# A change to a kernel

A Trainium2 kernel in Tile. Each change is traced through the code before it is run; then its result is given, and at the end why.

## The inputs

From the reference program:

~~~python
D_MODEL = 1024
BATCH = 1
SEQ = 256
DEPTH = 2
CHUNK = 64
HEAD_DIM = 64
D_POOL = D_MODEL // 4
POOL_WINDOWS = (2, 4, 8, 16)
N_POOL_GROUPS = len(POOL_WINDOWS)
POOL_GROUP = D_POOL // N_POOL_GROUPS
D_CHUNK = 3 * D_MODEL // 8
N_CHUNK_HEADS = D_CHUNK // HEAD_DIM
LEFT_CHUNKS = 8
BAND = (LEFT_CHUNKS + 1) * CHUNK
REL_CLIP = 128
D_SB = D_MODEL - D_POOL - D_CHUNK
N_SB_HEADS = D_SB // HEAD_DIM
SB_BLOCK = 128
D_IN = D_POOL + 3 * D_CHUNK + 3 * D_SB
D_FF = ((8 * D_MODEL // 3 + 127) // 128) * 128
N_EXPERTS = 8
TOP_K = 2
D_FF_EXPERT = D_FF
N_DENSE = (DEPTH + 1) // 2
N_MOE = DEPTH // 2
ALPHA = (2.0 * DEPTH) ** 0.25
BETA = (8.0 * DEPTH) ** -0.25
LN_EPS = 1e-5
RMS_EPS = 1e-6
NEG_INF = -1e30
GRID_W = 64
BLOCK = 128
NA_HEADS = 8
NA_ROW_K = 8
NA_COL_K = 16
SW_Q_HEADS = 8
SW_KV_HEADS = 2
SW_WINDOW = 128
DIFF_HEADS = 4
N_BRANCH = 3
BRANCH_W = 512
D_FF_2 = 2816
ROPE_THETA = 10000.0
EPS = 1e-6
NEG = -1e30
A_W = NA_HEADS * HEAD_DIM
B_QW = SW_Q_HEADS * HEAD_DIM
def setup_inputs(seed=0):
    out = dict(first_inputs(seed))
    for name, value in second_inputs(seed + 1).items():
        if name != "x":
            out[name + "_2"] = value
    return out
def setup_inputs(seed=0):
    import zlib
    import numpy as np
    out = dict(_drawn_inputs(seed))
    spreads = {}
    factors = {'pool_scale': 3.155, 'sw_sink_2': 8.0, 'diff_lambda_k1_2': 4.998, 'ffn2_post_g_2': 2.706}
    for name, (base, spread) in spreads.items():
        noise = np.random.default_rng([zlib.crc32(name.encode()), seed]).standard_normal(out[name].shape)
        drawn = base * np.exp(spread * noise) if base else spread * noise
        out[name] = __import__('jax').numpy.asarray(drawn.astype(out[name].dtype))
    for name, factor in factors.items():
        out[name] = (out[name] * factor).astype(out[name].dtype)
    return out
~~~

## The kernel

This version passes the check below. Parts that the changes do not touch are left out, as marked.

~~~python
import math
from contextlib import ExitStack
import numpy as np
import concourse.bass as bass
import concourse.tile as tile
from concourse import bass_utils, mybir
F32 = mybir.dt.float32
F32R = mybir.dt.float32r
BF16 = mybir.dt.bfloat16
I32 = mybir.dt.int32
AF = mybir.ActivationFunctionType
ALU = mybir.AluOpType
AX = mybir.AxisListType
PSUM = bass.MemoryType.PSUM
P = 128
D = 1024
S = 256
FF = 2816
NT = S // P
NK = D // P
NCH = FF // 256
NE = 8
DEPTH = 2
ALPHA = (2.0 * DEPTH) ** 0.25
# ... lines 25 to 27 left out
SLAB = 2048
POOL_WINDOWS = (2, 4, 8, 16)
def plan_columns(name, l, cols):
    return [("cols", name, l, tuple(cols), kq) for kq in range(2)]
def plan_rows(name, idx, n, base=0):
    return [("rows", name, idx, base + 256 * j) for j in range(n)]
def plan_ffn(names, idx):
    out = []
    def up(c):
        return [("up", names, idx, c, kq) for kq in range(2)]
    def down(c):
        return plan_rows(names[-1], idx, 1, 256 * c)
    out += up(0) + up(1)
    for c in range(2, NCH):
        out += down(c - 2) + up(c)
    out += down(NCH - 2) + down(NCH - 1)
# ... lines 44 to 54 left out
def stream_plan():
    plan = []
    for l in range(DEPTH):
        for ch in B1_CHUNKS:
            plan += plan_columns("w_in", l, ch)
        for j in range(4):
            plan.append(("rowpair", "w_out", l, B1_OUT_ROWS[2 * j], B1_OUT_ROWS[2 * j + 1]))
        if l % 2 == 0:
            plan += plan_ffn(("ffn_wg", "ffn_wu", "ffn_wd"), (l // 2,))
        else:
            for e in range(NE):
                plan += plan_ffn(("moe_wg", "moe_wu", "moe_wd"), (l // 2, e))
    for l in range(DEPTH):
        plan += plan_ffn(("ffn1_w_gu_2", "ffn1_w_down_2"), (l,))
        for c in range(3):
            plan += plan_columns("w_in_2", l, [(A0 + 512 * c, A0 + 512 * c + 512)])
        plan += plan_columns("w_in_2", l, [(B0, B0 + 512)])
        plan.append(("half", "w_in_2", l, B0 + 512))
# ... lines 73 to 82 stand in the diff
def lay_slab(item, inp, out):
    kind = item[0]
    if kind == "cols":
        _, name, l, cols, kq = item
        o = out.reshape(P, 4, 512)
        w = inp[name][l][512 * kq : 512 * kq + 512].reshape(4, P, -1)
        at = 0
        for a, b in cols:
            o[:, :, at : at + b - a] = w[:, :, a:b].transpose(1, 0, 2)
            at += b - a
    elif kind == "half":
        _, name, l, a = item
        w = inp[name][l][:, a : a + 256].reshape(8, P, 256)
        out.reshape(P, 8, 256)[:] = w.transpose(1, 0, 2)
    elif kind == "quad":
        _, name, idx, a = item
        w = inp[name][idx][:, a : a + 512].reshape(4, P, 512)
        out.reshape(P, 4, 512)[:] = w.transpose(1, 0, 2)
    elif kind == "up":
        _, names, idx, c, kq = item
# ... lines 103 to 109 left out
        r = slice(512 * kq, 512 * kq + 512)
        o[:, :, :256] = g[r].reshape(4, P, 256).transpose(1, 0, 2)
        o[:, :, 256:] = u[r].reshape(4, P, 256).transpose(1, 0, 2)
    elif kind == "rows":
        _, name, idx, r = item
        w = inp[name][idx][r : r + 256].reshape(2, P, 1024)
        out.reshape(P, 2, 1024)[:] = w.transpose(1, 0, 2)
    else:
        _, name, l, r0, r1 = item
        o = out.reshape(P, 2, 1024)
        o[:, 0] = inp[name][l][r0 : r0 + P]
# ... lines 121 to 127 stand in the diff
    f = np.float32
    c = np.zeros((P, CW), f)
    i = np.arange(P)
    c[:, C_IDENT : C_IDENT + P] = np.eye(P, dtype=f)
    c[:, C_IOTA : C_IOTA + P] = i[None, :]
    c[:, C_NTRI : C_NTRI + P] = -(i[:, None] >= i[None, :]).astype(f)
# ... lines 134 to 140 stand in the diff
    cos, sin = np.cos(ang.astype(np.float64)), np.sin(ang.astype(np.float64))
    sin[:, :32] *= -1.0
    for t in range(NT):
        r = slice(t * P, t * P + P)
        c[:, C_COS + 64 * t : C_COS + 64 * t + 64] = cos[r].astype(f)
        c[:, C_SIN + 64 * t : C_SIN + 64 * t + 64] = sin[r].astype(f)
    m = np.zeros((P, MW), f)
    for o in (0, 256):
        m[:, M_SB + o : M_SB + o + P] = np.where(i[:, None] < i[None, :], 0.0, -BIG)
        m[:, M_CH + o : M_CH + o + P] = np.where(i[None, :] // 64 <= i[:, None] // 64, 0.0, -BIG)
    col = i % 64
    j = np.arange(512) % 64
    start = np.clip(col - 8, 0, 48)
    ok = (j[None, :] >= start[:, None]) & (j[None, :] < start[:, None] + 16)
    m[:, M_A : M_A + 512] = np.where(ok, 0.0, -BIG)
    k = np.arange(256)
    for t in range(NT):
        ok = np.abs(i[:, None] + P * t - k[None, :]) <= 128
        m[:, M_B + 256 * t : M_B + 256 * t + 256] = np.where(ok, 0.0, -BIG)
    pool = np.zeros((P, 4, 384), f)
    tt = np.arange(S)
    for g, w in enumerate(POOL_WINDOWS):
        mt = np.zeros((S, S))
# ... lines 164 to 171 left out
class Vectors:
    def __init__(self):
        self.at, self.n = {}, 0
    def add(self, key, size):
        self.at[key] = self.n
# ... lines 177 to 190 left out
REL_W = 384
RPB_W = 128
class Program:
# ... lines 194 to 202 left out
        self.ps = pool("ps", 1, space=PSUM)
        self.gp = pool("gains", 4)
        self.sp = pool("small", 3)
        self.next_raw = self.next_split = self.freed = 0
        self.raw, self.slabs = {}, {}
        self.bg, self.begun, self.credit, self.every, self.width = [], set(), 0, 12, 2
        self.uid = 0
        self.setup()
    def nm(self, s):
        self.uid += 1
        return f"{s}_{self.uid}"
    def psum(self, tag, bufs, shape=(P, 512), dt=F32):
        return self.ps.tile(list(shape), dt, tag=tag, name=self.nm(tag), bufs=bufs)
    def mmp(self):
        return self.psum("mm", 2)
    def trp(self):
        return self.psum("tr", 2)
    def accp(self):
        return self.psum("acc", 4)
    def small(self, w, tag=None):
        if tag:
            return self.tp.tile([P, w], F32, tag=tag, name=self.nm("s"), bufs=1)
        return self.sp.tile([P, w], F32, tag=f"s{w}", name=self.nm("s"), bufs=8)
    def more(self, upto_split):
        nc = self.nc
        n = len(PLAN)
        while self.next_split < min(n, upto_split):
            i = self.next_split
            self.load(i + self.RAW)
            raw = self.raw.pop(i)
            hi = self.wp.tile([P, SLAB], F32R, tag="hi", name=f"hi_{i}")
            lo = self.wp.tile([P, SLAB], F32R, tag="lo", name=f"lo_{i}")
# ... lines 235 to 240 left out
    def load(self, upto):
        while self.next_raw < min(len(PLAN), upto):
            i = self.next_raw
            raw = self.rawp.tile([P, SLAB], F32, tag="raw", name=f"raw_{i}")
# ... lines 245 to 255 left out
    def free(self, upto):
        for i in range(self.freed, upto):
            self.slabs.pop(i)
        self.freed = upto
        self.more(upto + self.RING)
# ... lines 261 to 280 left out
    def finish(self, gens):
        while any(g in self.bg for g in gens):
            self.step()
    def setup(self):
        nc, cp = self.nc, self.cp
        self.ident = cp.tile([P, P], F32, name="ident")
        nc.scalar.dma_start(out=self.ident, in_=self.a["consts"][:, C_IDENT : C_IDENT + P])
        self.x = [cp.tile([P, D], F32, name=f"x{t}") for t in range(NT)]
# ... lines 289 to 294 left out
        self.xTh = cp.tile([P, NK, S], F32R, name="xTh")
        self.xTl = cp.tile([P, NK, S], F32R, name="xTl")
        self.xh = [self.xTh[:, :, t * P : t * P + P] for t in range(NT)]
        self.xl = [self.xTl[:, :, t * P : t * P + P] for t in range(NT)]
        self.iota = self.cst(C_IOTA, P)
        self.ones = self.cst(C_ONE, 1)
        cb = cp.tile([P, MW + 2 * P], BF16, name="constsb")
        for h in range(2):
            m = self.wide("masks")
            s = slice(h * (MW // 2), (h + 1) * (MW // 2))
            nc.sync.dma_start(out=m[:, : MW // 2], in_=self.a["masks"][:, s])
            nc.vector.tensor_copy(cb[:, s], m[:, : MW // 2])
        nc.vector.tensor_copy(cb[:, MW : MW + P], self.ident)
        nc.vector.tensor_copy(cb[:, MW + P :], self.cst(C_TRI, P))
        self.identb, self.trib = cb[:, MW : MW + P], cb[:, MW + P :]
        self.mask = {k: cb[:, o : o + w] for k, o, w in (("s", M_SB, 384), ("c", M_CH, 384), ("a", M_A, 512), ("b", M_B, 512))}
        self.negones = cp.tile([P, P], F32, name="negones")
        nc.gpsimd.memset(self.negones, -1.0)
        self.onesb = cp.tile([P, P], BF16, name="onesb")
        nc.gpsimd.memset(self.onesb, 1.0)
# ... lines 315 to 322 stand in the diff
        t = self.wide("g")
        self.bcast(t[:, :n], key, l, off, n)
        return t
    def bcast(self, out, key, l, off, n):
        v = self.a["vecs"]
        src = bass.AP(tensor=v.tensor, offset=self.vec.at[(key, l)] + off, ap=[[0, P], [1, n]])
        self.nc.gpsimd.dma_start(out=out, in_=src)
    def mm3(self, out, xh, xl, wh, wl, start, stop):
        mm = self.nc.tensor.matmul
        mm(out, lhsT=xh, rhs=wh, start=start, stop=False)
        mm(out, lhsT=xh, rhs=wl, start=False, stop=False)
        mm(out, lhsT=xl, rhs=wh, start=False, stop=stop)
    def project(self, out, xh, xl, slabs, width=512):
        per = SLAB // width
        k = 0
        n = per * len(slabs)
        for s in slabs:
            hi, lo = self.slabs[s]
            for j in range(per):
                c = slice(j * width, j * width + width)
                self.mm3(out, xh[:, k, :], xl[:, k, :], hi[:, c], lo[:, c], k == 0, k == n - 1)
                k += 1
                self.tick(3 * width / 512)
# ... lines 346 to 359 stand in the diff
        nc = self.nc
        x = self.x[t]
        st = self.small(12)
        for h in range(2):
            nc.vector.bn_stats(st[:, 6 * h : 6 * h + 6], x[:, 512 * h : 512 * h + 512])
        mv = self.small(2)
        nc.vector.bn_aggr(mv, st.rearrange("p (a b) -> p a b", a=2))
        ve = self.small(1)
        nc.vector.tensor_scalar(ve, mv[:, 1:2], LN_EPS, None, ALU.add)
        r = self.small(1)
        self.rpow(r, ve)
        for h in range(2):
            s = slice(512 * h, 512 * h + 512)
            nc.vector.scalar_tensor_tensor(x[:, s], x[:, s], mv[:, 0:1], g[:, s], ALU.subtract, ALU.mult)
        for h in range(2):
            s = slice(512 * h, 512 * h + 512)
            nc.vector.scalar_tensor_tensor(x[:, s], x[:, s], r, b[:, s], ALU.mult, ALU.add)
    def rms_scale(self, ss, n, eps, mul=1.0):
        w = ss.shape[-1]
        e = self.small(w)
        m = 1.0 / (mul * mul)
        self.nc.vector.tensor_scalar(e, ss, m / n, m * eps, ALU.mult, ALU.add)
# ... lines 382 to 384 left out
    def row_scale(self, halves):
# ... lines 386 to 388 left out
        self.nc.vector.tensor_scalar(e, ss[:, 0:1], ss[:, 1:2], D * RMS_EPS, ALU.add, ALU.add)
        self.rpow(r, e)
        return r
    def rms_pre(self, t, g):
        u = self.wide("u")
        cut = [slice(512 * h, 512 * h + 512) for h in range(2)]
        r = self.row_scale(lambda h: self.x[t][:, cut[h]])
        for s in cut:
            self.nc.vector.scalar_tensor_tensor(u[:, s], self.x[t][:, s], 32.0, g[:, s], ALU.mult, ALU.mult)
        for s in cut:
            self.nc.vector.tensor_scalar(u[:, s], u[:, s], r, None, ALU.mult)
        self.transpose_x(t, u, self.xh[t], self.xl[t])
# ... lines 401 to 410 left out
        ps = self.mmp()
        self.project(ps, xh, xl, slabs)
        return self.glu(ps, hh, hl)
    def glu(self, ps, hh, hl):
# ... lines 415 to 418 left out
        def turn():
            tr = self.trp()
# ... lines 421 to 424 left out
    def down_unit(self, banks, hh, hl, slab, first, last):
        hi, lo = self.slabs[slab]
# ... lines 427 to 430 left out
    def ffn(self, toks, xh, xl, names, idx, done, mid=None):
        acc, H, turns = {}, {}, []
        def up(c, t, s):
            H[c, t] = [self.tp.tile([P, 2, P], F32R, tag=f"h{v}", name=self.nm("h"), bufs=3 * len(toks)) for v in "hl"]
            turn = self.up_unit(xh[t], xl[t], s, *H[c, t])
            settle()
            turns.append(turn)
# ... lines 438 to 440 left out
        def down(c, t, s):
            if t not in acc:
                acc[t] = [self.accp() for _ in range(2)]
            self.down_unit(acc[t], *H.pop((c, t)), s, c == 0, c == NCH - 1)
            settle()
        def take_up(c):
            return [i for kq in range(2) for i in self.take(1, ("up", names, idx, c, kq))]
# ... lines 448 to 450 left out
        for t in toks:
            up(0, t, u0)
            up(1, t, u1)
        self.free(u1[-1] + 1)
        for c in range(2, NCH - 1):
            d = take_down(c - 2)
            for t in toks:
                down(c - 2, t, d)
            self.free(d + 1)
            u = take_up(c)
            for t in toks:
                up(c, t, u)
            self.free(u[-1] + 1)
            if mid:
                mid(c)
        c = NCH - 1
        d = take_down(c - 2)
        for t in toks:
            down(c - 2, t, d)
# ... lines 470 to 484 stand in the diff
        self.free(d2 + 1)
    def to_features(self, dst, src, n, scale=1.0):
        ps = self.trp()
        for k in range(n):
            self.nc.tensor.transpose(ps[:, k * P : k * P + P], src[:, k * P : k * P + P], self.ident)
        self.nc.scalar.mul(dst, ps[:, : n * P].rearrange("p (k t) -> p k t", k=n), scale)
    def hybrid(self, l):
        nc, tc = self.nc, self.tc
        mm = nc.tensor.matmul
        with tc.tile_pool(name=f"hyb{l}", bufs=1) as tp:
            self.tp = tp
            t_ = lambda w, tag, dt=F32, bufs=1: tp.tile([P] + list(w), dt, tag=tag, name=self.nm(tag), bufs=bufs)
# ... lines 497 to 500 left out
            src = bass.AP(tensor=self.a["rel"].tensor, offset=l * 6 * REL_W, ap=[[1, P], [REL_W, 6], [1, 256]])
            q.dma_start(out=rel, in_=src)
            poolm = []
            for j in range(2):
                g = self.wide("poolm")
                q.dma_start(out=g[:, :768], in_=self.a["poolm"][:, 768 * j : 768 * j + 768])
                poolm.append(g[:, :768].rearrange("p (g t) -> p g t", g=2))
# ... lines 508 to 512 left out
            up = t_([NT, 256], "upool")
# ... lines 514 to 548 left out
            def finish(g, j, o, col, pre=None):
                if j == 0:
                    sq[g] = self.wide("sq").rearrange("p (j t) -> p j t", j=4)
                if pre is None:
                    nc.scalar.activation(sq[g][:, j, :], o, AF.Square)
                    s = col
                else:
                    nc.scalar.activation(sq[g][:, j, :], o, AF.Square, scale=pre)
                    s = self.small(1)
                    nc.vector.tensor_tensor(s, col, pre, ALU.mult)
                nc.scalar.activation(yh[g][:, j, :], o, AF.Identity, scale=s)
                nc.vector.scalar_tensor_tensor(
                    yl[g][:, j, :], o, s, yh[g][:, j, :].bitcast(F32), ALU.mult, ALU.subtract
                )
# ... lines 563 to 607 left out
            def chunk(j):
                both = []
                part = (slice(0, P), slice(P, 384))
                for i, h in enumerate((2 * j, 2 * j + 1)):
# ... lines 612 to 618 left out
                    mx, sm, rs = self.small(2), self.small(2), self.small(2)
# ... lines 620 to 635 left out
                for s in both:
                    yield
                    tr = self.trp()
# ... lines 639 to 670 left out
            s0, s1 = chunk_slabs(0), chunk_slabs(1)
# ... lines 672 to 689 left out
            def out(g, k, n, t, r):
                tt = slice(t * P, t * P + P)
                for h in range(2):
                    ps = self.mmp()
                    for j in range(n):
                        hi, lo = self.slabs[ws[(k + j) // 2]]
# ... lines 696 to 700 left out
            scale = {}
# ... lines 702 to 717 left out
    def mixer(self, l):
        nc, tc = self.nc, self.tc
        mm = nc.tensor.matmul
        with tc.tile_pool(name=f"mix{l}", bufs=1) as tp:
            self.tp = tp
            t_ = lambda w, tag, dt=F32, bufs=1: tp.tile([P] + list(w), dt, tag=tag, name=self.nm(tag), bufs=bufs)
            def rpb_bias(h):
                b = t_([6, 64], "rpb", bufs=3)
                for r in range(2):
                    src = bass.AP(
# ... lines 728 to 750 left out
            def proj(t, slabs, width=512):
                ps = self.mmp()
                self.project(ps[:, :width], self.xh[t], self.xl[t], slabs, width)
                return ps
# ... lines 755 to 776 left out
            def keys_first(p):
                tr = self.trp()
# ... lines 779 to 797 left out
            def head_a(h, q, k):
# ... lines 799 to 801 left out
                mx, sm, rs = self.small(2), self.small(2), self.small(2)
# ... lines 803 to 815 left out
            def head_b(h, q, k):
# ... lines 817 to 819 left out
                mx, sm, rs, es = self.small(2), self.small(2), self.small(2), self.small(2)
# ... lines 821 to 844 left out
            def head_c(h, q, k, v, o):
                pm, rs = [], self.small(4)
# ... lines 847 to 889 left out
                tr = self.trp()
# ... lines 891 to 894 left out
            s0, s1 = slabs2(A0), slabs2(A0 + 512)
# ... lines 896 to 899 left out
            s0 = slabs2(A0 + 1024)
            for t in range(NT):
                nc.scalar.copy(v[:, t, :], proj(t, s0))
            self.free(s0[-1] + 1)
# ... lines 904 to 906 left out
            s0 = slabs2(B0)
            s1 = self.take(1, ("half", "w_in_2", l))
            for t in range(NT):
                rope_feats(q, proj(t, s0), t, 0.125)
            for t in range(NT):
                ps = proj(t, s1, 256)
                w = t_([512], "pj", bufs=2)
# ... lines 914 to 918 left out
                nc.scalar.copy(v[:, t, :], ps[:, P:256])
            self.free(s1[-1] + 1)
            ob = oT()
            wb = self.beside([pair(head_b, j, q, k, v, lambda h: 64 * (h // 4), ob) for j in range(4)])
            self.finish(wa)
            q, k, v = qkv()
            for c, d, scale in ((0, q, 0.125), (1, k, 1.0), (2, None, None)):
                s0 = slabs2(C0 + 512 * c)
                for t in range(NT):
                    ps = proj(t, s0)
                    if d is None:
                        nc.scalar.copy(v[:, t, :], ps)
                    else:
                        rope_feats(d, ps, t, scale)
# ... lines 933 to 952 stand in the diff
                        for k in range(4):
                            w = slice(k * 512, k * 512 + 512)
                            self.mm3(ps, o[0][:, k, tt], o[1][:, k, tt], hi[:, w], lo[:, w], k == 0, k == 3)
                            self.tick(3)
                        g, d = gt[t], merged[t][:, f]
                        if n == 0:
                            nc.vector.scalar_tensor_tensor(d, g, 1.0, ps, ALU.add, ALU.mult)
# ... lines 960 to 976 stand in the diff
                for h in range(2):
                    for k in range(NK):
                        hi, lo = self.slabs[ws[k // 2]]
                        w = slice((k % 2) * 1024 + h * 512, (k % 2) * 1024 + h * 512 + 512)
                        self.mm3(
                            banks[h], self.xh[t][:, k, :], self.xl[t][:, k, :], hi[:, w], lo[:, w], k == 0, k == NK - 1
                        )
                self.rms_post(t, banks, gpost, 1.0)
                self.rms_pre(t, gpre)
            self.free(ws[-1] + 1)
    def dense(self, l):
        nc = self.nc
        g, b = self.gain("ln2_g", l), self.gain("ln2_b", l)
        def done(t, banks):
            for h in range(2):
                xs = self.x[t][:, 512 * h : 512 * h + 512]
                nc.vector.scalar_tensor_tensor(xs, xs, ALPHA, banks[h], ALU.mult, ALU.add)
            self.layer_norm(t, g, b)
            self.transpose_x(t, self.x[t], self.xh[t], self.xl[t])
        with self.tc.tile_pool(name=f"ffn{l}", bufs=1) as self.tp:
            self.ffn(range(NT), self.xh, self.xl, ("ffn_wg", "ffn_wu", "ffn_wd"), (l // 2,), done)
    def route(self, l, tp):
        nc = self.nc
        mm = nc.tensor.matmul
# ... lines 1001 to 1016 stand in the diff
        other, own = lg.unsqueeze(2).to_broadcast(sh), lg.unsqueeze(3).to_broadcast(sh)
        gt, eq = t_([NT, NE, NE], "gt"), t_([NT, NE, NE], "eq")
# ... lines 1019 to 1029 stand in the diff
        for i in range(2):
            nc.vector.tensor_scalar(m[i], rank, float(i), None, ALU.is_equal)
            nc.vector.tensor_tensor(tmp, lg, m[i], ALU.mult)
            nc.vector.tensor_reduce(v[i], tmp, AX.X, ALU.add)
        e, w = t_([NT], "e"), t_([NT], "w")
        nc.vector.tensor_tensor(e, v[1], v[0], ALU.subtract)
        nc.scalar.activation(e, e, AF.Exp)
# ... lines 1037 to 1069 stand in the diff
            with tc.For_i(0, NE, 1) as e:
                own = self.small(NE, tag="own")
                nc.vector.tensor_scalar(own, self.iota[:, :NE], cur, None, ALU.is_equal)
                nc.vector.tensor_scalar(cur, cur, 1.0, None, ALU.add)
                pos, gt = self.small(NT, tag="pos"), self.small(NT, tag="gt")
                for dst, src in ((pos, posm), (gt, gate)):
                    tmp = self.small(NT * NE, tag="tmp")
                    for t in range(NT):
                        nc.vector.tensor_tensor(tmp[:, NE * t : NE * t + NE], src[:, t], own, ALU.mult)
                    nc.vector.tensor_reduce(dst, tmp.rearrange("p (t e) -> p t e", t=NT), AX.X, ALU.add)
                nc.vector.tensor_scalar(pos, pos, -float(P), None, ALU.add)
                pm = self.tp.tile([P, NT, S], F32R, tag="pm", name=self.nm("pm"), bufs=1)
                for t in range(NT):
                    nc.vector.tensor_scalar(pm[:, t, :P], self.iota, pos[:, t : t + 1], None, ALU.is_equal)
                st = self.tp.tile([P, 2, S], F32R, tag="st", name=self.nm("st"), bufs=2)
                tr = self.trp()
# ... lines 1086 to 1118 stand in the diff
        for h in range(2):
            f = slice(512 * h, 512 * h + 512)
            self.split(yh[:, f], yl[:, f], banks[h])
        for t in range(NT):
            for h in range(2):
                f = slice(512 * h, 512 * h + 512)
                ps = self.mmp()
                c = slice(t * P, t * P + P)
                mm(ps, lhsT=s[:, c], rhs=yh[:, f], start=True, stop=False)
# ... lines 1128 to 1165 stand in the diff
                    for i, src in enumerate((xth, xtl)):
                        for t in range(NT):
                            mm(
                                ps[:, i * S : i * S + S],
                                lhsT=src[t][:, k * P : k * P + P],
                                rhs=pm[:, t, :],
                                start=t == 0,
                                stop=t == NT - 1,
                            )
# ... lines 1175 to 1189 stand in the diff
                    g = gather(pr + 1)
                    nxt = next(g)
                    expert(2 * pr + 1, *cur, lambda c: next(g, None))
                    for _ in g:
# ... lines 1194 to 1203 stand in the diff
        def done(t, banks):
            self.rms_post(t, banks, gpost, 0.5)
            if gpre is not None:
                self.rms_pre(t, gpre)
            else:
                self.nc.sync.dma_start(out=self.a["out"][0, t * P : t * P + P, :], in_=self.x[t])
        with self.tc.tile_pool(name=f"{which}_{l}", bufs=1) as self.tp:
            self.ffn(range(NT), self.xh, self.xl, (f"{which}_w_gu_2", f"{which}_w_down_2"), (l,), done)
    def run(self):
# ... lines 1213 to 1216 left out
            if self.stop == step:
                for t in range(NT):
                    self.nc.sync.dma_start(out=self.a["out"][0, t * P : t * P + P, :], in_=self.x[t])
                return True
            return False
        for t in range(NT):
            self.transpose_x(t, self.x[t], self.xh[t], self.xl[t])
        for l in range(DEPTH):
# ... lines 1225 to 1236 stand in the diff
                return
            self.mixer(l)
            if over():
                return
            self.half_ffn(l, "ffn2", ("ffn1_pre_g_2", l + 1) if l + 1 < DEPTH else None)
            if l + 1 < DEPTH and over():
                return
        assert self.taken == len(PLAN)
def host_arrays(inp):
    f = np.float32
    a = {}
    w = np.empty((len(PLAN), P, SLAB), f)
    for i, item in enumerate(PLAN):
        lay_slab(item, inp, w[i])
    a["w"] = w
    a["x"] = np.ascontiguousarray(inp["x"][0])
    a["consts"], a["masks"], a["poolm"] = shape_constants()
    v = vector_map()
    flat = np.zeros((1, v.n), f)
    for (k, l), o in v.at.items():
        d = np.ravel(inp[k][l])
        flat[0, o : o + d.size] = d
    a["vecs"] = flat
    cols = np.zeros((DEPTH, P, 10), f)
    for l in range(DEPTH):
        for j, r in enumerate(B1_OUT_ROWS):
# ... lines 1263 to 1266 left out
    pw = np.zeros((DEPTH, P, 2, P), f)
# ... lines 1268 to 1271 left out
    at = np.minimum(np.arange(REL_W) - 127, 128) + 128
# ... lines 1273 to 1293 left out
~~~

## The check

Each version is built for the chip and then run in the instruction-level simulator with its race detector on. The run must end, and the outputs must be finite and agree with the reference within bounds. A version can fail by a data race, a semaphore race, a deadlock, NaN or inf, wrong values, a read of memory that it has not written, or a refusal by the build. The simulator fills memory that was never written with NaN and refuses most reads of bytes that still belong to an earlier tile. Tile gives a tile its slot at its first write; tiles of one tag take their slots in the order in which the code first writes them, while other ready work may be reordered; a deadlock over slots is found when the kernel is built.

## Change 1, to the kernel above

~~~diff
--- before.py
+++ after.py
@@ -73,10 +73,14 @@
         for c in range(3):
             plan += plan_columns("w_in_2", l, [(C0 + 512 * c, C0 + 512 * c + 512)])
         for n in range(3):
+            gates, values = [], []
             for c in range(2):
                 g = G0 + 1024 * n + 512 * c
-                plan += plan_columns("w_in_2", l, [(g, g + 512)])
-                plan.append(("quad", "w_branch_2", (l, n), 512 * c))
+                gates.append(plan_columns("w_in_2", l, [(g, g + 512)]))
+                values.append([("quad", "w_branch_2", (l, n), 512 * c)])
+            order = (0, 0, 1, 1) if n < 2 else (0, 1, 0, 1)
+            for i, c in enumerate(order):
+                plan += (gates if (i % 2 == 0 if n < 2 else i < 2) else values)[c]
         plan += plan_rows("w_out_2", (l,), 4)
         plan += plan_ffn(("ffn2_w_gu_2", "ffn2_w_down_2"), (l,))
     return plan
@@ -121,7 +125,7 @@
         o[:, 1] = inp[name][l][r1 : r1 + P]
 PLAN = stream_plan()
 MOE_FIRST = next(i for i, it in enumerate(PLAN) if it[0] == "up" and it[1][0] == "moe_wg")
-C_IDENT, C_IOTA, C_NTRI, C_TRI, C_LOW, C_ONE = 0, 128, 256, 384, 512, 576
+C_IDENT, C_IOTA, C_NTRI, C_TRI, C_LOW, C_ONE, C_SUM = 0, 128, 256, 384, 512, 576, 584
 C_COS, C_SIN, CW = 592, 720, 848
 M_SB, M_CH, M_A, M_B, MW = 0, 384, 768, 1280, 1792
 def shape_constants():
@@ -134,7 +138,8 @@
     c[:, C_TRI : C_TRI + P] = (i[:, None] < i[None, :]).astype(f)
     low = (np.arange(8)[None, :] < np.arange(8)[:, None]).astype(f)
     c[:, C_LOW : C_LOW + 64] = low.reshape(1, 64)
-    c[:, C_ONE : C_ONE + 16] = 1.0
+    c[:, C_ONE] = 1.0
+    c[:16, C_SUM : C_SUM + 8] = np.tile(np.eye(8, dtype=f), (2, 1))
     inv = f(10000.0) ** (-np.arange(0, 64, 2, dtype=f) / f(64))
     ang = np.arange(S, dtype=f)[:, None] * inv[None, :].astype(f)
     ang = np.concatenate([ang, ang], axis=-1)
@@ -315,8 +320,8 @@
         self.junk = cp.tile([P, 512], BF16, name="junk")
         self.mhalf = cp.tile([P, 16], F32, name="mhalf")
         nc.gpsimd.memset(self.mhalf, -0.5)
-    def wide(self, name):
-        return self.gp.tile([P, D], F32, tag="g", name=self.nm(name))
+    def wide(self, name, dt=F32):
+        return self.gp.tile([P, D], dt, tag="g", name=self.nm(name))
     def cst(self, at, n):
         return self.c[:, at - P : at - P + n]
     def gain(self, key, l, off=0, n=D):
@@ -346,14 +351,21 @@
     def split(self, hi, lo, src):
         self.nc.scalar.copy(hi, src)
         self.nc.vector.tensor_tensor(lo, src, hi.bitcast(F32), ALU.subtract)
+    def transpose_half(self, t, h, src, hi, lo, scale=None):
+        ps = self.trp()
+        for k in range(4):
+            f = 4 * h + k
+            self.nc.tensor.transpose(ps[:, k * P : k * P + P], src[:, f * P : f * P + P], self.ident)
+        v = ps.rearrange("p (k t) -> p k t", k=4)
+        hi, lo = hi[:, 4 * h : 4 * h + 4, :], lo[:, 4 * h : 4 * h + 4, :]
+        if scale is None:
+            self.split(hi, lo, v)
+        else:
+            self.nc.scalar.mul(hi, v, scale)
+            self.nc.vector.scalar_tensor_tensor(lo, v, scale, hi.bitcast(F32), ALU.mult, ALU.subtract)
     def transpose_x(self, t, src, hi, lo):
         for h in range(2):
-            ps = self.trp()
-            for k in range(4):
-                f = 4 * h + k
-                self.nc.tensor.transpose(ps[:, k * P : k * P + P], src[:, f * P : f * P + P], self.ident)
-            v = ps.rearrange("p (k t) -> p k t", k=4)
-            self.split(hi[:, 4 * h : 4 * h + 4, :], lo[:, 4 * h : 4 * h + 4, :], v)
+            self.transpose_half(t, h, src, hi, lo)
     def rpow(self, out, src):
         self.nc.gpsimd.tensor_tensor(out, src, self.mhalf[:, : src.shape[-1]], ALU.pow)
     def layer_norm(self, t, g, b):
@@ -470,15 +482,10 @@
         self.free(d + 1)
         u = take_up(c)
         d1, d2 = take_down(c - 1), take_down(c)
-        t0, rest = toks[0], toks[1:]
-        up(c, t0, u)
-        down(c - 1, t0, d1)
-        for t in rest:
+        for t in toks:
             up(c, t, u)
-        down(c, t0, d2)
-        done(t0, acc[t0])
-        self.free(u[-1] + 1)
-        for t in rest:
+            if t == toks[-1]:
+                self.free(u[-1] + 1)
             down(c - 1, t, d1)
             down(c, t, d2)
             done(t, acc[t])
@@ -933,20 +940,21 @@
                 self.free(s0[-1] + 1)
             self.finish(wb)
             merged = [t_([4, S], n, bufs=2).rearrange("p k t -> p (k t)") for n in "qk"]
-            def branch(n, o, wait=()):
+            def branch(n, o):
                 bg = self.gain("b_gate_2", l, n * D)
-                for c in range(2):
+                def gates(c, tags):
                     s0 = slabs2(G0 + 1024 * n + 512 * c)
+                    gt = [t_([512], tag, bufs=b) for tag, b in tags]
+                    for t in range(NT):
+                        ps = proj(t, s0)
+                        nc.vector.tensor_tensor(gt[t], ps, bg[:, 512 * c : 512 * c + 512], ALU.add)
+                        nc.scalar.activation(gt[t], gt[t], AF.Tanh, scale=0.5)
+                    self.free(s0[-1] + 1)
+                    return gt
+                def values(c, gt):
                     sb = self.take(1, ("quad", "w_branch_2", (l, n), 512 * c))[0]
                     f = slice(512 * c, 512 * c + 512)
-                    gt = [t_([512], f"gt{t}") for t in range(NT)]
-                    for t in range(NT):
-                        ps = proj(t, s0)
-                        nc.vector.tensor_tensor(gt[t], ps, bg[:, f], ALU.add)
-                        nc.scalar.activation(gt[t], gt[t], AF.Tanh, scale=0.5)
-                    self.free(s0[-1] + 1)
                     hi, lo = self.slabs[sb]
-                    self.finish(wait)
                     for t in range(NT):
                         ps = self.mmp()
                         tt = slice(t * P, t * P + P)
@@ -960,17 +968,25 @@
                         else:
                             nc.vector.scalar_tensor_tensor(g, g, 1.0, ps, ALU.add, ALU.mult)
                             nc.vector.tensor_tensor(d, d, g, ALU.add)
+                        if n == 2:
+                            self.transpose_half(t, c, merged[t], self.xh[t], self.xl[t], 0.5)
                     self.free(sb + 1)
+                own = [("gt0", 1), ("gt1", 1)]
+                if n < 2:
+                    for c in range(2):
+                        values(c, gates(c, own))
+                else:
+                    gt = [gates(0, [("pj", 2)] * 2), gates(1, own)]
+                    self.finish(wc)
+                    for c in range(2):
+                        values(c, gt[c])
             branch(0, oa)
             oc = oT()
             wc = self.beside([head_c(h, q, k, v, oc) for h in range(4)])
             branch(1, ob)
-            branch(2, oc, wc)
+            branch(2, oc)
             gpost = self.gain("mix_post_g_2", l)
             gpre = self.gain("ffn2_pre_g_2", l)
-            for t in range(NT):
-                nc.vector.tensor_scalar(merged[t], merged[t], 0.5, None, ALU.mult)
-                self.transpose_x(t, merged[t], self.xh[t], self.xl[t])
             ws = [self.take(1, ("rows", "w_out_2", (l,), 256 * j))[0] for j in range(4)]
             for t in range(NT):
                 banks = [self.accp() for _ in range(2)]
@@ -1001,16 +1017,18 @@
         t_ = lambda w, tag, dt=F32: tp.tile([P] + list(w), dt, tag=tag, name=self.nm(tag), bufs=1)
         rt = t_([NK, NE], "rt")
         nc.gpsimd.dma_start(out=rt, in_=self.a["router"][l // 2])
-        rh, rl = t_([NK, NE], "rh", F32R), t_([NK, NE], "rl", F32R)
-        self.split(rh, rl, rt)
+        rs = t_([NK, 2 * NE], "rs", F32R)
+        self.split(rs[:, :, :NE], rs[:, :, NE:], rt)
         ps = self.trp()
         for k in range(NK):
-            self.mm3(ps[:NE, :S], rh[:, k, :], rl[:, k, :], self.xTh[:, k, :], self.xTl[:, k, :], k == 0, k == NK - 1)
-        lt = tp.tile([NE, S], F32, tag="lt", name=self.nm("lt"), bufs=1)
-        nc.vector.tensor_copy(lt, ps[:NE, :S])
+            mm(ps[: 2 * NE, :S], lhsT=rs[:, k, :], rhs=self.xTh[:, k, :], start=k == 0, stop=False)
+            mm(ps[: 2 * NE, :S], lhsT=rs[:, k, :], rhs=self.xTl[:, k, :], start=False, stop=k == NK - 1)
+        lt = tp.tile([2 * NE, S], F32, tag="lt", name=self.nm("lt"), bufs=1)
+        nc.vector.tensor_copy(lt, ps[: 2 * NE, :S])
         ps = self.trp()
         for t in range(NT):
-            nc.tensor.transpose(ps[:, NE * t : NE * t + NE], lt[:, t * P : t * P + P], self.ident[:NE, :NE])
+            c = slice(NE * t, NE * t + NE)
+            mm(ps[:, c], lhsT=lt[:, t * P : t * P + P], rhs=self.cst(C_SUM, NE)[: 2 * NE], start=True, stop=True)
         lg = t_([NT, NE], "lg")
         nc.vector.tensor_copy(lg, ps[:, : NT * NE].rearrange("p (t e) -> p t e", t=NT))
         sh = [P, NT, NE, NE]
@@ -1019,11 +1037,23 @@
         low = self.cst(C_LOW, 64).rearrange("p (a b) -> p a b", a=NE)
         nc.vector.tensor_tensor(gt, other, own, ALU.is_gt)
         nc.vector.tensor_tensor(eq, other, own, ALU.is_equal)
-        for t in range(NT):
-            nc.vector.tensor_tensor(eq[:, t], eq[:, t], low, ALU.mult)
+        nc.vector.tensor_tensor(eq, eq, low.unsqueeze(1).to_broadcast(sh), ALU.mult)
         nc.vector.tensor_tensor(gt, gt, eq, ALU.add)
         rank = t_([NT, NE], "rank")
         nc.vector.tensor_reduce(rank, gt, AX.X, ALU.add)
+        sel = t_([NT, NE], "sel")
+        selb = t_([NT, NE], "selb", BF16)
+        nc.vector.tensor_scalar(selb, rank, 1.5, None, ALU.is_lt)
+        nc.vector.tensor_scalar(sel, rank, 1.5, None, ALU.is_lt)
+        ps = self.trp()
+        mm(ps[:, 0:NE], lhsT=self.trib, rhs=selb[:, 0], start=True, stop=True)
+        mm(ps[:, NE : 2 * NE], lhsT=self.trib, rhs=selb[:, 1], start=True, stop=False)
+        mm(ps[:, NE : 2 * NE], lhsT=self.onesb, rhs=selb[:, 0], start=False, stop=True)
+        pos = ps[:, : 2 * NE].rearrange("p (t e) -> p t e", t=NT)
+        posm = t_([NT, NE], "posm")
+        nc.vector.scalar_tensor_tensor(posm, pos, 1.0, sel, ALU.add, ALU.mult)
+        nc.vector.tensor_scalar(posm, posm, -1.0, None, ALU.add)
+        yield posm
         m = [t_([NT, NE], f"m{i}") for i in range(2)]
         v = [t_([NT], f"v{i}") for i in range(2)]
         tmp = t_([NT, NE], "tmp")
@@ -1037,33 +1067,21 @@
         nc.vector.tensor_scalar(w, e, 1.0, None, ALU.add)
         nc.vector.reciprocal(w, w)
         nc.vector.tensor_tensor(e, e, w, ALU.mult)
-        gate, posm = t_([NT, NE], "gate"), t_([NT, NE], "posm")
+        gate = t_([NT, NE], "gate")
         bw = lambda a: a.unsqueeze(2).to_broadcast([P, NT, NE])
         nc.vector.tensor_tensor(gate, m[0], bw(w), ALU.mult)
         nc.vector.tensor_tensor(tmp, m[1], bw(e), ALU.mult)
         nc.vector.tensor_tensor(gate, gate, tmp, ALU.add)
-        sel = t_([NT, NE], "sel")
-        selb = t_([NT, NE], "selb", BF16)
-        nc.vector.tensor_tensor(sel, m[0], m[1], ALU.add)
-        nc.vector.tensor_copy(selb, sel)
-        ps = self.trp()
-        mm(ps[:, 0:NE], lhsT=self.trib, rhs=selb[:, 0], start=True, stop=True)
-        mm(ps[:, NE : 2 * NE], lhsT=self.trib, rhs=selb[:, 1], start=True, stop=False)
-        mm(ps[:, NE : 2 * NE], lhsT=self.onesb, rhs=selb[:, 0], start=False, stop=True)
-        pos = ps[:, : 2 * NE].rearrange("p (t e) -> p t e", t=NT)
-        nc.vector.scalar_tensor_tensor(posm, pos, 1.0, sel, ALU.add, ALU.mult)
-        nc.vector.tensor_scalar(posm, posm, -1.0, None, ALU.add)
         ps = self.trp()
         for t in range(NT):
             mm(ps[:, :NE], lhsT=self.onesb, rhs=selb[:, t], start=t == 0, stop=t == NT - 1)
         most, count = t_([1], "most"), t_([1], "count", I32)
         nc.vector.tensor_reduce(most, ps[:, :NE], AX.X, ALU.max)
         nc.vector.tensor_copy(count, most)
-        return gate, posm, count
+        yield gate, count
     def crowded(self, gate, posm, count, xth, xtl):
         nc, tc = self.nc, self.tc
         mm = nc.tensor.matmul
-        big = lambda tag, shape, dt: self.tp.tile([P] + shape, dt, tag=tag, name=self.nm(tag), bufs=2)
         with tc.If(nc.values_load(count[0:1, 0:1], min_val=0, max_val=S) > P):
             cur = self.small(1, tag="cur")
             nc.vector.memset(cur, 0.0)
@@ -1086,33 +1104,36 @@
                 for t in range(NT):
                     nc.tensor.transpose(tr[:, t * P : t * P + P], pm[:, t, :P].bitcast(F32), self.ident)
                 nc.scalar.copy(st[:, 0], tr[:, :S])
-                xe = big("xel", [2, NK, P], F32R)
+                xe = [self.wide("xe", F32R).rearrange("p (k t) -> p k t", k=NK) for _ in range(2)]
                 for k in range(NK):
                     for i, src in enumerate((xth, xtl)):
                         ps = self.trp()
                         for t in range(NT):
                             mm(ps[:, :P], lhsT=src[t][:, k * P : k * P + P], rhs=pm[:, t, :P], start=t == 0, stop=t == NT - 1)
-                        nc.scalar.copy(xe[:, i, k, :], ps[:, :P])
+                        nc.scalar.copy(xe[i][:, k, :], ps[:, :P])
+                hi, lo = [a.rearrange("p k t -> p (k t)") for a in (self.xTh, self.xTl)]
                 def slab(j):
-                    raw = big("xeh", [SLAB], F32)
-                    nc.sync.dma_start(out=raw, in_=self.a["w"][bass.ds(e * (3 * NCH) + (MOE_FIRST + j), 1)].squeeze(0))
-                    hi, lo = big("xeh", [SLAB], F32R), big("xel", [SLAB], F32R)
-                    self.split(hi, lo, raw)
-                    return hi, lo
+                    w = self.a["w"][bass.ds(e * (3 * NCH) + (MOE_FIRST + j), 1)].squeeze(0)
+                    for q in range(2):
+                        f = slice(q * D, q * D + D)
+                        raw = self.wide("raw")
+                        nc.sync.dma_start(out=raw, in_=w[:, f])
+                        self.split(hi[:, f], lo[:, f], raw)
                 acc = [self.accp() for _ in range(2)]
                 for c in range(NCH):
                     ps = self.mmp()
                     for kq in range(2):
-                        hi, lo = slab(2 * c + kq if c < 2 else 3 * c - 1 + kq)
+                        slab(2 * c + kq if c < 2 else 3 * c - 1 + kq)
                         for j in range(4):
                             k, w = 4 * kq + j, slice(512 * j, 512 * j + 512)
-                            self.mm3(ps, xe[:, 0, k, :], xe[:, 1, k, :], hi[:, w], lo[:, w], k == 0, k == NK - 1)
+                            self.mm3(ps, xe[0][:, k, :], xe[1][:, k, :], hi[:, w], lo[:, w], k == 0, k == NK - 1)
                     h = [self.tp.tile([P, 2, P], F32R, tag=f"h{v}", name=self.nm("h"), bufs=3) for v in "hl"]
                     self.glu(ps, *h)()
-                    self.slabs["more"] = slab(3 * c + 4 if c < NCH - 1 else 3 * NCH - 1)
+                    slab(3 * c + 4 if c < NCH - 1 else 3 * NCH - 1)
+                    self.slabs["more"] = hi, lo
                     self.down_unit(acc, *h, "more", c == 0, c == NCH - 1)
                 self.scatter(acc, st[:, 0], gt)
-    def scatter(self, banks, s, gate):
+    def scatter(self, banks, s, gate, after=None):
         nc = self.nc
         mm = nc.tensor.matmul
         yh, yl = [self.tp.tile([P, D], F32R, tag=f"y{v}", name=self.nm("y"), bufs=1) for v in "hl"]
@@ -1128,38 +1149,29 @@
                 mm(ps, lhsT=s[:, c], rhs=yl[:, f], start=False, stop=True)
                 xs = self.x[t][:, f]
                 nc.vector.scalar_tensor_tensor(xs, ps, gate[:, t : t + 1], xs, ALU.mult, ALU.add)
-    def moe(self, l):
+            if after:
+                after(t)
+    def moe(self, l, pre=None):
         nc, tc = self.nc, self.tc
         mm = nc.tensor.matmul
         names = ("moe_wg", "moe_wu", "moe_wd")
         with tc.tile_pool(name=f"moe{l}", bufs=1) as tp:
             self.tp = tp
             t_ = lambda w, tag, dt=F32, bufs=1: tp.tile([P] + list(w), dt, tag=tag, name=self.nm(tag), bufs=bufs)
-            gate, posm, count = self.route(l, tp)
-            whole = lambda a: a.rearrange("p k t -> p (k t)")
-            xth = [whole(self.xTh)[:, t * D : t * D + D] for t in range(NT)]
-            xtl = [whole(self.xTl)[:, t * D : t * D + D] for t in range(NT)]
-            for t in range(NT):
-                self.split(xth[t], xtl[t], self.x[t])
-            for t in range(NT):
-                nc.vector.tensor_scalar(self.x[t], self.x[t], ALPHA, None, ALU.mult)
-            self.crowded(gate, posm, count, xth, xtl)
+            xth = [t_([D], f"xth{t}", F32R) for t in range(NT)]
+            xtl = [t_([D], f"xtl{t}", F32R) for t in range(NT)]
+            self.split(xth[0], xtl[0], self.x[0])
+            routing = self.route(l, tp)
+            posm = next(routing)
+            self.split(xth[1], xtl[1], self.x[1])
             def gather(pr):
                 pm = t_([NT, S], "pm", F32R)
-                for t in range(NT):
-                    for i in range(2):
-                        e = 2 * pr + i
-                        nc.vector.tensor_scalar(
-                            pm[:, t, i * P : i * P + P], self.iota, posm[:, t, e : e + 1], None, ALU.is_equal
-                        )
+                iota = self.iota.unsqueeze(1).to_broadcast([P, 2, P])
+                for t in range(NT):
+                    own = posm[:, t, 2 * pr : 2 * pr + 2].unsqueeze(2).to_broadcast([P, 2, P])
+                    nc.vector.tensor_tensor(pm[:, t, :].rearrange("p (i s) -> p i s", i=2), iota, own, ALU.is_equal)
+                xe = [self.xTh, self.xTl] if pr % 2 else [t_([NK, S], f"xe{v}", F32R) for v in "hl"]
                 st = t_([2, S], "st", F32R, bufs=2)
-                tr = self.trp()
-                for i in range(2):
-                    for t in range(NT):
-                        c = i * S + t * P
-                        nc.tensor.transpose(tr[:, c : c + P], pm[:, t, i * P : i * P + P].bitcast(F32), self.ident)
-                nc.scalar.copy(st, tr.rearrange("p (i q) -> p i q", i=2))
-                xe = [t_([NK, S], f"xe{v}", F32R, bufs=2) for v in "hl"]
                 yield st, xe
                 for k in range(NK):
                     ps = self.trp()
@@ -1175,15 +1187,29 @@
                     nc.scalar.copy(xe[0][:, k, :], ps[:, :S])
                     nc.vector.tensor_copy(xe[1][:, k, :], ps[:, S:])
                     yield
-            def expert(e, st, xe, mid):
-                i = e % 2
-                c = slice(i * P, i * P + P)
-                done = lambda _, banks: self.scatter(banks, st[:, i], gate[:, :, e])
-                self.ffn([0], [xe[0][:, :, c]], [xe[1][:, :, c]], names, (l // 2, e), done, mid)
+                tr = self.trp()
+                for i in range(2):
+                    for t in range(NT):
+                        c = i * S + t * P
+                        nc.tensor.transpose(tr[:, c : c + P], pm[:, t, i * P : i * P + P].bitcast(F32), self.ident)
+                nc.scalar.copy(st, tr.rearrange("p (i q) -> p i q", i=2))
             g = gather(0)
             cur = next(g)
             for _ in g:
                 pass
+            gate, count = next(routing)
+            for t in range(NT):
+                nc.scalar.mul(self.x[t], self.x[t], ALPHA)
+            self.crowded(gate, posm, count, xth, xtl)
+            def expert(e, st, xe, mid, after=None):
+                i = e % 2
+                c = slice(i * P, i * P + P)
+                done = lambda _, banks: self.scatter(banks, st[:, i], gate[:, :, e], after)
+                self.ffn([0], [xe[0][:, :, c]], [xe[1][:, :, c]], names, (l // 2, e), done, mid)
+            def norms(t):
+                self.layer_norm(t, gg, gb)
+                if pre is not None:
+                    self.rms_pre(t, gp)
             for pr in range(NE // 2):
                 expert(2 * pr, *cur, None)
                 if pr + 1 < NE // 2:
@@ -1194,10 +1220,9 @@
                         pass
                     cur = nxt
                 else:
-                    expert(2 * pr + 1, *cur, None)
-            gg, gb = self.gain("ln2_g", l), self.gain("ln2_b", l)
-            for t in range(NT):
-                self.layer_norm(t, gg, gb)
+                    gg, gb = self.gain("ln2_g", l), self.gain("ln2_b", l)
+                    gp = self.gain(*pre) if pre else None
+                    expert(2 * pr + 1, *cur, None, norms)
     def half_ffn(self, l, which, next_pre):
         gpost = self.gain(f"{which}_post_g_2", l)
         gpre = self.gain(*next_pre) if next_pre else None
@@ -1225,12 +1250,9 @@
             self.hybrid(l)
             if over():
                 return
-            self.dense(l) if l % 2 == 0 else self.moe(l)
+            self.dense(l) if l % 2 == 0 else self.moe(l, ("ffn1_pre_g_2", 0))
             if over():
                 return
-        g = self.gain("ffn1_pre_g_2", 0)
-        for t in range(NT):
-            self.rms_pre(t, g)
         for l in range(DEPTH):
             self.half_ffn(l, "ffn1", ("mix_pre_g_2", l))
             if over():
~~~

### Trace

1. Hunks in order.
- `stream_plan`: the slab order for `n == 2` becomes gates 0, gates 1, values 0, values 1.
- Constants: `C_SUM` at 584, and the ones block shrinks to one column.
- `wide` takes a dtype (pool `gains`, tag "g", 4 slots).
- `transpose_half` is new, with a scale (PSUM tag "tr").
- `ffn` tail: token order and the place of one `free`.
- `branch`: split into `gates` and `values`; tags "pj", "gt0", "gt1"; writes `self.xh`.
- `route`: one `rs` of 16 columns, a summing matmul, earlier `posm`, two yields.
- `crowded`: `xe` and `raw` move to tag "g", slabs to `xTh`/`xTl`.
- `scatter`: an `after` callback. `moe`: own `xth`/`xtl`, `xe` alternates, `st` is written last, norms move inside.
- `run`: the separate `rms_pre` goes.

2. Plan against consumption. For n=0, `order` is (0,0,1,1), and even i picks gates: gates0, values0, gates1, values1. The code runs `values(c, gates(c, own))` for c=0,1, the same order. For n=2, (0,1,0,1) with `i < 2` gives gates0, gates1, values0, values1, and the code calls both `gates` before both `values`. Each gates entry has two slabs and each values entry one. Every `free` moves upward. `MOE_FIRST` lies in the earlier part of the plan and keeps its index.

3. Constants. `C_SUM` + 8 = 592 = `C_COS`, so nothing overlaps. Columns 577 to 583 are now zero; the printed user is `self.ones = self.cst(C_ONE, 1)`, one column. `np.tile(np.eye(8), (2, 1))` is 16x8 and fits `c[:16, 584:592]`. The load of `self.c` is among left-out lines, but `cst` already reaches columns on both sides of 584.

4. `ffn` tail, two tokens, c=10. Can `down(10, t0)` read H[10,0] before its turn has filled it? `up(10,0)` settles older turns and appends its own. `down(9,0)` pops H[9,0] and then calls `settle()`, which runs the turn of (10,0). Then `down(10,0)` reads filled tiles. Token 1 repeats this. The free of `u` comes after the last token's `up`, the last reader. The accumulators need 2x2 = 4 banks of 4. `done(t0)` may rewrite `xh[0]`, whose last read, `up(10,0)`, is already issued; token 1 reads `xh[1]`. With toks=[0] the free follows the sole `up`. The order holds.

5. Mixer, n=2: does a projection still need `xh` when `transpose_half` overwrites it? Both gates calls, all four `proj`, precede `values`, and `self.finish(wc)` completes the background heads first. `wc` is assigned before `branch(2, oc)`, so the closure finds it. For c=0 the transposes take f = 0..3, merged columns 0..511, whose last addition `tensor_tensor(d, d, g, ALU.add)` stands just before; c=1 takes 4..7. `w_out` therefore finds all eight k, scaled by 0.5. `lo` is `v*0.5 - hi`, with one PSUM input and one SBUF input, which the Trainium skill's PSUM page permits for VectorE. The banks go through tag "tr".

6. Gate slots. `gates(0, ...)` fills both "pj" slots and they stay live until `values(0)`. Would an intervening "pj" user deadlock? `gates(1, own)` uses gt0 and gt1, whose branch 1 readers are done. The rope projections that print "pj" came earlier. The body of `head_c` is left out, so whether it takes "pj" cannot be settled here. This remains a residual risk.

7. Router. `rs[:, :, :NE]` gets hi and the other half gets lo through `split`, all F32R. The matmuls write `ps[:16, :256]`, with start at k=0 on the first and stop at k=7 on the second. Rows 0..7 hold rh·x and rows 8..15 rl·x. Next, lhsT `lt` [16,128] with rhs [16,8] gives [128,8], the sum of both halves, and both operands are F32. The two start=True groups share a bank; the first has ended and the columns are disjoint. Clearing bits does not clear data, as the PSUM page says. Nothing is lost.

8. `low.unsqueeze(1).to_broadcast(sh)` is [P,2,8,8], equal to `eq`. `rank < 1.5` selects ranks 0 and 1, the old m0+m1. `posm` is written before the first yield, `gate` and `count` before the second; `selb` is still live for the count.

9. Order in `moe`. The splits of x[0] and x[1] precede `nc.scalar.mul(self.x[t], self.x[t], ALPHA)`. `gather(0)` uses xth/xtl, both tokens written by then. In `gather`, `iota` [P,2,P] is compared with broadcast `posm`; both are SBUF from partition 0, so the VectorE quadrant hazard is absent. Sizes: xeh and xel lose 2x8 KiB and xth/xtl add 4x4 KiB, growth zero.

10. `xe` lifetimes. pr=0 uses own tiles, pr=1 `xTh`, pr=2 own, pr=3 `xTh`. `gather(1)` writes `xTh` during expert 1, whose operand is the own pair. `gather(2)` writes the own pair during expert 3; its last reader was expert 1. `gather(3)` runs in expert 5 and overwrites pair 1's data, finished at expert 3. The eight `mid` calls are c=2..9; `for _ in g` drains the rest and writes `st` before expert 2pr+2 reads it. `st` has 2 slots: the old pair and the new. `pm` has one, and its transposes are issued before the next gather writes.

11. `crowded`. Does it destroy live data? `xTh` was last read by `route`; the first expert pair sits in its own tiles. `st` of gather(0) holds one slot and crowded's `st` the other; gather(0)'s `pm` is free. Tag "g": `xe` holds 2 of 4 and `raw` circulates in the rest, released by its own split. Per slab, q=0,1 write columns 0..1023 and 1024..2047, all of SLAB. The down slab overwrites `hi` after the up matmuls in code order, and `self.slabs["more"] = hi, lo` names those bytes. Tile orders the WAR, as all tiles are tracked. The slab indices are unchanged: c=2 gives 5,6.

12. Final norms. gg, gb and gp take 3 "g" slots and `u` the fourth; the second token's `u` waits for the first's transposes, which do not depend on it. Could `row_scale` need a fifth? Its body is partly left out; the printed call passes only a reader. `after(t)` follows both h additions into x[t]. `rms_pre` writes `xh[t]`, the storage of pair 3's `xe`, but every `up` of expert 7 is issued before `done`. `yh`, `yl` and `st` are separate. Pre is ("ffn1_pre_g_2", 0), and the only moe layer is l=1, so the removed loop in `run` is replaced exactly.

13. Weighing. No printed line yields a fault. The riskiest new access is the reuse of `xTh` as slab buffer, gathered operand and final transpose target; it is closed by `xe = [self.xTh, self.xTl] if pr % 2 else ...` together with xth/xtl's own tiles. What remains is slot pressure: "pj" across `finish(wc)`, and "g" in the norms, which would surface as a deadlock at build. The forecast is a pass.

Verdict before the run: it passes the check (chance of passing: 86 in 100).

### Result

The version passed the check.

## Why change 1 passed

A near version deadlocked:

~~~text
DeadlockException: Deadlock detected!
Tile hi_65_4523 (needed by I-4525, InstTensorCopy from kernel.py::242) is waiting for a slot of tag 'hi' of pool 'wts' (bufs=4); all of that tag's slots are held by hi_61_3478, hi_62_3486, hi_63_3494, hi_64_3502.
Tile raw_69_4529 (needed by I-4530, InstDMACopy from kernel.py::250) is waiting for a slot of tag 'raw' of pool 'raw' (bufs=4); all of that tag's slots are held by raw_65_3484, raw_66_3492, raw_67_3500, raw_68_4521.
Tile xel_517_3718 (needed by I-3681, BassTileConditionalBlock from kernel.py::1086) is waiting for a slot of tag 'xel' of pool 'moe1' (bufs=1); all of that tag's slots are held by xel_486_3572.
[cut]
~~~

From that version to this one (the hunks that bear on the fault; one other is left out):

~~~diff
--- before.py
+++ after.py
@@ -321,6 +321,6 @@
         self.mhalf = cp.tile([P, 16], F32, name="mhalf")
         nc.gpsimd.memset(self.mhalf, -0.5)
-    def wide(self, name):
-        return self.gp.tile([P, D], F32, tag="g", name=self.nm(name))
+    def wide(self, name, dt=F32):
+        return self.gp.tile([P, D], dt, tag="g", name=self.nm(name))
     def cst(self, at, n):
         return self.c[:, at - P : at - P + n]
@@ -1083,5 +1083,4 @@
         nc, tc = self.nc, self.tc
         mm = nc.tensor.matmul
-        big = lambda tag, shape, dt: self.tp.tile([P] + shape, dt, tag=tag, name=self.nm(tag), bufs=1)
         with tc.If(nc.values_load(count[0:1, 0:1], min_val=0, max_val=S) > P):
             cur = self.small(1, tag="cur")
@@ -1106,5 +1105,5 @@
                     nc.tensor.transpose(tr[:, t * P : t * P + P], pm[:, t, :P].bitcast(F32), self.ident)
                 nc.scalar.copy(st[:, 0], tr[:, :S])
-                xe = big("xel", [2, NK, P], F32R)
+                xe = [self.wide("xe", F32R).rearrange("p (k t) -> p k t", k=NK) for _ in range(2)]
                 for k in range(NK):
                     for i, src in enumerate((xth, xtl)):
@@ -1112,10 +1111,13 @@
                         for t in range(NT):
                             mm(ps[:, :P], lhsT=src[t][:, k * P : k * P + P], rhs=pm[:, t, :P], start=t == 0, stop=t == NT - 1)
-                        nc.scalar.copy(xe[:, i, k, :], ps[:, :P])
+                        nc.scalar.copy(xe[i][:, k, :], ps[:, :P])
                 hi, lo = [a.rearrange("p k t -> p (k t)") for a in (self.xTh, self.xTl)]
                 def slab(j):
-                    raw = big("xeh", [SLAB], F32)
-                    nc.sync.dma_start(out=raw, in_=self.a["w"][bass.ds(e * (3 * NCH) + (MOE_FIRST + j), 1)].squeeze(0))
-                    self.split(hi, lo, raw)
+                    w = self.a["w"][bass.ds(e * (3 * NCH) + (MOE_FIRST + j), 1)].squeeze(0)
+                    for q in range(2):
+                        f = slice(q * D, q * D + D)
+                        raw = self.wide("raw")
+                        nc.sync.dma_start(out=raw, in_=w[:, f])
+                        self.split(hi[:, f], lo[:, f], raw)
                 acc = [self.accp() for _ in range(2)]
                 for c in range(NCH):
~~~

Change 1 runs `gather(0)` before `self.crowded(...)`, so the first pair's operands are live across the `tc.If` block. `gather(0)` allocates `t_([NK, S], f"xe{v}", F32R)`, whose tags come out as "xeh" and "xel", one slot each in pool `moe1`.

The near version's `crowded` drew from the same tags: `xe = big("xel", [2, NK, P], F32R)` with `bufs=1`, and `raw = big("xeh", [SLAB], F32)`. The message shows `xel_517_3718`, needed by the `BassTileConditionalBlock` I-3681, waiting while `xel_486_3572` holds the only slot. The holder is likely the low half from `gather(0)`. Experts 0 and 1 read it, and their matmuls write tiles of tag "mm", which the block also writes; tiles of one tag are first written in code order, so those matmuls come after the block and the slot cannot be released before the block that needs it. The full `hi` and `raw` tags are likely the weight stream backed up behind those experts.

This version takes the block's operands from another pool: `self.wide("xe", F32R)` and `raw = self.wide("raw")`, tag "g" with 4 slots. In `moe`, the gains `gg`, `gb` and `gp` are allocated only in the last pair, so two slots hold `xe` and two serve `raw`.

In the kernel before the change the names also coincided, but `crowded` ran before `gather(0)` and the tags had two slots. The rule, that tiles of one tag share its slots, comes from the code's tags and the message.

On a chip. No chip run of this version is shown, and a pass in the simulator leaves that open.

The trace in hindsight. The forecast was right. Step 11 decided it: it counted `xe` at 2 of 4 "g" slots, left the rest for `raw`, and noted that the first pair sits in its own tiles.

It did not say that those tiles carry the tags "xeh" and "xel", or that `crowded` had used the same tags, so the reason the move to "g" was needed is missing. Step 13 named the reuse of `xTh` as the riskiest access instead.

The pass settles the doubts over "pj" across `finish(wc)` (step 6) and over "g" in the norms (step 12). Step 4 rested on the left-out body of `settle`, step 6 on that of `head_c`, and step 12 partly on `row_scale`.

To carry over. When a producer is moved ahead of a conditional block and its tiles are read after it, expand computed tag names such as `f"xe{v}"` and check that the block needs no slot of a tag those tiles already fill.
